# A change to a kernel

A Trainium2 kernel in Tile. Each change is traced through the code before it is run; then its result is given, and at the end why.

## The inputs

From the reference program:

~~~python
D_MODEL = 1024
BATCH = 1
SEQ = 512
DEPTH = 1
D_MIX = D_MODEL
N_HEADS = 8
N_KV_HEADS = 2
HEAD_DIM = 64
D_ATTN = N_HEADS * HEAD_DIM
D_KV = N_KV_HEADS * HEAD_DIM
WINDOW = 128
BLOCK = 128
D_GMLP = D_MIX - D_ATTN
CHUNK = 128
N_GMLP_GROUPS = 8
GMLP_GROUP_DIM = D_GMLP // N_GMLP_GROUPS
D_IN = D_ATTN + 2 * D_KV + 2 * D_GMLP
N_EXPERTS = 16
CAPACITY_FACTOR = 2
D_FF_EXPERT = 2816
EPS = 1e-6
MASK_VALUE = -1e30
kernel_name = "hymba_ec_hybrid_encoder_block"
_drawn_inputs = setup_inputs
def setup_inputs(seed: int = 0) -> dict:
    key = jax.random.key(seed)
    ks = jax.random.split(key, 24)
    nrm = jax.random.normal
    L, D = DEPTH, D_MODEL
    return {
        "x": nrm(ks[0], (BATCH, SEQ, D), jnp.float32),
        "c": nrm(ks[1], (BATCH, D), jnp.float32),
        "w_ada": nrm(ks[2], (L, D, 6 * D), jnp.float32) * (0.5 * D ** -0.5),
        "b_ada": 0.01 * nrm(ks[3], (L, 6 * D), jnp.float32),
        "norm_pre_mix": 1.0 + 0.1 * nrm(ks[4], (L, D), jnp.float32),
        "norm_post_mix": 1.0 + 0.1 * nrm(ks[5], (L, D), jnp.float32),
        "w_in": nrm(ks[6], (L, D, D_IN), jnp.float32) * D ** -0.5,
        "sink": 0.5 * nrm(ks[7], (L, N_HEADS), jnp.float32),
        "sgu_ln_g": 1.0 + 0.1 * nrm(ks[8], (L, D_GMLP), jnp.float32),
        "sgu_ln_b": 0.01 * nrm(ks[9], (L, D_GMLP), jnp.float32),
        "w_s": nrm(ks[10], (L, N_GMLP_GROUPS, CHUNK, CHUNK), jnp.float32) * CHUNK ** -0.5,
        "b_s": 1.0 + 0.1 * nrm(ks[11], (L, N_GMLP_GROUPS, CHUNK), jnp.float32),
        "norm_out_attn": 1.0 + 0.1 * nrm(ks[12], (L, D_ATTN), jnp.float32),
        "norm_out_gmlp": 1.0 + 0.1 * nrm(ks[13], (L, D_GMLP), jnp.float32),
        "w_out": nrm(ks[14], (L, D_MIX, D), jnp.float32) * D_MIX ** -0.5,
        "norm_pre_ffn": 1.0 + 0.1 * nrm(ks[15], (L, D), jnp.float32),
        "norm_post_ffn": 1.0 + 0.1 * nrm(ks[16], (L, D), jnp.float32),
        "w_router": nrm(ks[17], (L, D, N_EXPERTS), jnp.float32) * D ** -0.5,
        "w_gate": nrm(ks[18], (L, N_EXPERTS, D, D_FF_EXPERT), jnp.float32) * D ** -0.5,
        "w_up": nrm(ks[19], (L, N_EXPERTS, D, D_FF_EXPERT), jnp.float32) * D ** -0.5,
        "w_down": nrm(ks[20], (L, N_EXPERTS, D_FF_EXPERT, D), jnp.float32) * D_FF_EXPERT ** -0.5,
    }
def setup_inputs(seed=0):
    import zlib
    import numpy as np
    out = dict(_drawn_inputs(seed))
    spreads = {}
    factors = {'sink': 6.305, 'sgu_ln_b': 17.039}
    for name, (base, spread) in spreads.items():
        noise = np.random.default_rng([zlib.crc32(name.encode()), seed]).standard_normal(out[name].shape)
        drawn = base * np.exp(spread * noise) if base else spread * noise
        out[name] = __import__('jax').numpy.asarray(drawn.astype(out[name].dtype))
    for name, factor in factors.items():
        out[name] = (out[name] * factor).astype(out[name].dtype)
    return out
~~~

## The kernel

This version passes the check below. Parts that the changes do not touch are left out, as marked.

~~~python
from contextlib import ExitStack
import concourse.bass as bass
import concourse.tile as tile
from concourse import mybir
from concourse._compat import with_exitstack
F32 = mybir.dt.float32
F32R = mybir.dt.float32r
BF16 = mybir.dt.bfloat16
I32 = mybir.dt.int32
AF = mybir.ActivationFunctionType
OP = mybir.AluOpType
P = 128
S, D = 512, 1024
NB = S // P
KD = D // P
NH, NKV, HD = 8, 2, 64
DA = NH * HD
DKV = NKV * HD
DG = D - DA
NG = 8
DIN = DA + 2 * DKV + 2 * DG
NE = 16
FF = 2816
FH = FF // 2
CAP = 2 * S // NE
EPS = 1e-6
N1, N2 = 6, 3
RPAD = 248
_SET = dict(dynamic_dma_scratch_size=1024)
NJ = FH // P
LAG = 2
WPL = {0: 1, 1: 5, 2: 3, 3: 0}
ORDER = (0, 0, 0, 1, 2, 3)
SEQ = "d0 m1 q0 d1 m2 d2 m3 q1 d3 m4 q2 d4 m5 q3 d5 m6 q4 d6 m7 a0 q5 d7 a1 q6 a2 q7 a3"
U0 = 2
GS, RS = 20, 20
M3 = (10, 11, 12, 13, 15)
GV = 7
AE = (5, 11, 13)
YC = (10, 12, 14, 17)
HIP = (1, 3, 5, 7)
ZC = (7, 9, 11, 13)
XC = (13, 15, 17, 21)
OWS = (8, 9, 6, 7)
TINY = 2.0 ** -126
ALPHA = (2 / 3) ** 0.2
GUESS = 520466879.0
@with_exitstack
def encoder_block(ctx, tc, x, c, w_ada, b_ada, norm_pre_mix, norm_post_mix, w_in, sink, sgu_ln_g,
# ... lines 50 to 52 left out
    cp = ctx.enter_context(tc.tile_pool(name="cp", bufs=1))
    rs = ctx.enter_context(tc.tile_pool(name="rs", bufs=2))
    ps = ctx.enter_context(tc.tile_pool(name="ps", bufs=8, space=bass.MemoryType.PSUM))
    def phase(name, side, bufs=1):
        st = ExitStack()
        return st, st.enter_context(tc.tile_pool(name=name, bufs=bufs, side=side, reuse_waits="tile"))
# ... lines 59 to 61 left out
    def slot(shape, name="s"):
        return sl.tile([P] + shape, F32, name=name, tag="slot")
    def place(i, shape, dt, name):
        return cp.tile([P] + shape, dt, name=name, tag=f"place{i}")
    def bank(name="b"):
        return ps.tile([P, 512], F32, name=name, tag="bank")
    def rows_of(ap):
        return ap.rearrange("(k p) f -> p k f", p=P)
    def by_row(v):
        return v.rearrange("(k p) -> k p", p=P)
    prm = ea.tile([P, 2, P], F32, name="prm")
    prm2 = ea.tile([12, 2 * P], F32, name="prm2")
    col, prows = {}, {}
    def params(i, lst):
        row = 0
        for nm, ap, n in lst:
            nc.sync.dma_start(prm[row:row + n, i], ap)
            col[nm] = (i, row)
            row += n
        prows[i] = row
        return row
    np0 = params(0, (("c", by_row(c[0]), 8), ("ba", by_row(b_ada[0]), 48), ("npm", by_row(norm_pre_mix[0]), 8)))
    x_sb = cp.tile([P, NB, D], F32, name="x_sb")
# ... lines 85 to 96 left out
    def load_gu(s, i):
        lo = 1280 if s == "g" else 768
        t = slot([4, 512], name="wi") if i else place("gu".index(s), [4, 512], F32, "wi")
        nc.sync.dma_start(t, rows_of(w_in[0, i * 512:(i + 1) * 512, lo:lo + 512]))
        w_gu[s, i] = t
    def more_loads():
# ... lines 103 to 110 left out
        nsink = at.tile([P, NH], F32, name="nsink")
        nc.sync.dma_start(nsink, sink.to_broadcast([P, NH]))
        wr = cp.tile([P, KD, NE], F32, name="wr")
# ... lines 114 to 117 left out
        sgu = ea.tile([P, 2 * D], F32, name="sgu")
# ... lines 119 to 121 left out
    def load_wst():
        nonlocal wst
        wst = slot([NG, P], name="wst")
        nc.sync.dma_start(wst, w_s[0].rearrange("g t s -> t g s"))
    wsT = lng = lnb = wst = nsink = wr = None
    ident = cp.tile([P, P], F32, name="ident")
# ... lines 128 to 130 left out
    ones = cp.tile([P, 9], F32, name="ones")[:, 0:1]
    nc.gpsimd.memset(ones, 1.0)
    iota64 = cp.tile([P, CAP], F32, name="iota64")
    nc.gpsimd.iota(iota64, pattern=[[1, CAP]], base=0, channel_multiplier=0,
                   allow_small_or_imprecise_dtypes=True)
    before = cp.tile([P, 3 * P + S], BF16, name="before")
# ... lines 137 to 139 left out
    dist = at.tile([P, 3 * P], BF16, name="dist")
    qs = cp.tile([P, 4], F32, name="qs")
    for h in range(NH):
        nc.gpsimd.memset(qs[h // 4 * 64:h // 4 * 64 + 64, h % 4:h % 4 + 1], -HD ** -0.5 * 2.0 ** (h + 1))
    wsp = cp.tile([P, KD, 32], F32, name="wsp")
    nc.gpsimd.memset(wsp, 0.0)
    fold = cp.tile([P, NE], F32, name="fold")
    def t2k(shape, dt=F32, name="t2"):
        return ea.tile([P] + shape, dt, name=name, tag="t2", bufs=3)
    def make_dist():
        d, neg = t2k([3 * P]), t2k([3 * P])
        nc.gpsimd.iota(d, pattern=[[1, 3 * P]], base=-P, channel_multiplier=-1,
                       allow_small_or_imprecise_dtypes=True)
        nc.gpsimd.tensor_scalar(neg, d, -1.0, 0.0, op0=OP.mult, op1=OP.add)
        nc.vector.tensor_tensor(dist, d, neg, op=OP.max)
        nc.gpsimd.affine_select(out=dist, in_=dist, compare_op=OP.is_ge, fill=256e30, base=0,
                                pattern=[[1, 3 * P]], channel_multiplier=-1)
        nc.gpsimd.affine_select(out=dist, in_=dist, compare_op=OP.is_ge, fill=256e30, base=2 * P,
                                pattern=[[-1, 3 * P]], channel_multiplier=1)
    def rsqrt(dst, h, n):
        i = rs.tile([P, n], I32, name="rs_i", tag=f"rs_i{min(n, 2)}", bufs=2 if n == 1 else 1)
        nc.vector.tensor_scalar(i, h.bitcast(I32), -0.5, GUESS, op0=OP.mult, op1=OP.add)
        y = i.bitcast(F32)
        t = rs.tile([P, n], F32, name="rs_t", tag=f"rs_t{min(n, 2)}", bufs=2 if n == 1 else 1)
        def square():
            if n == 1:
                nc.vector.scalar_tensor_tensor(t, y, h, y, op0=OP.mult, op1=OP.mult)
            else:
                nc.vector.tensor_tensor(t, y, y, op=OP.mult)
                nc.vector.tensor_tensor(t, t, h, op=OP.mult)
        square()
        p = rs.tile([P, n], F32, name="rs_p", tag=f"rs_y{min(n, 2)}")
        nc.vector.scalar_tensor_tensor(p, t, 5 / 3 / ALPHA ** 2, t, op0=OP.add, op1=OP.mult)
        z = rs.tile([P, n], F32, name="rs_y", tag=f"rs_y{min(n, 2)}")
        nc.vector.scalar_tensor_tensor(z, p, 1.25 / ALPHA ** 4, y, op0=OP.add, op1=OP.mult)
        y = z
        square()
        nc.vector.scalar_tensor_tensor(dst, t, 1.5, y, op0=OP.add, op1=OP.mult)
    def sumsq(dst, src, junk):
        nc.scalar.activation(junk, src, AF.Square, accum_out=dst)
    pc = [cp.tile([P, n], F32, name=f"pc{i}") for i, n in enumerate((64, 64))]
    def pcol(nm, k, n=1):
        i, r = col[nm]
        return pc[i][:, r + k:r + k + n]
    def param_cols(i, n):
        p = bank("pp")
        nc.tensor.transpose(p[:, :n], prm[:n, i], ident[:n, :n])
        nc.vector.tensor_copy(pc[i][:, :n], p[:, :n])
    param_cols(0, np0)
    cs = cp.tile([P, 8], F32, name="cs")
    nc.scalar.activation(cs, pcol("c", 0, 8), AF.Exp, scale=-1.0)
    nc.vector.tensor_scalar(cs, cs, 1.0, None, op0=OP.add)
    nc.vector.reciprocal(cs, cs)
    nc.vector.tensor_tensor(cs, cs, pcol("c", 0, 8), op=OP.mult)
    nc.vector.tensor_scalar(pcol("ba", 8, 8), pcol("ba", 8, 8), 1.0, None, op0=OP.add)
    pp = cp.tile([P, 2, 12], F32, name="pp2")
    def pair_cols():
        p = bank("pp")
        for i in range(2):
            nc.tensor.transpose(p[:, i * 12:(i + 1) * 12], prm2[:, i::2], ident[:12, :12])
        nc.vector.tensor_copy(pp, p[:, :24].rearrange("p (i r) -> p i r", i=2))
        nc.vector.tensor_scalar(pp[:, :, 4:8], pp[:, :, 4:8], 1.0, None, op0=OP.add)
    junk = ea.tile([P, D], BF16, name="junk")
    ssx = cp.tile([P, NB], F32, name="ssx")
    rx = cp.tile([P, NB], F32, name="rx")
    xT = [place(i, [4, S], F32, "xT") for i in range(2)]
    rxb = ea.tile([P, S], F32, name="rxb")
    def x_cols(b):
        for i in range(2):
            p = bank()
            for k in range(4):
                kk = i * 4 + k
                nc.tensor.transpose(p[:, k * P:(k + 1) * P], x_sb[:, b, kk * P:(kk + 1) * P], ident)
            o, v = xT[i][:, :, b * P:(b + 1) * P], p.rearrange("p (k t) -> p k t", k=4)
            if b < NB - 1:
                nc.vector.tensor_copy(o, v)
            else:
                nc.scalar.activation(o, v, AF.Copy)
    def x_rsqrt(b0, b1):
        v = ssx[:, b0:b1]
        nc.vector.tensor_scalar(v, v, -0.5 / D, -0.5 * EPS, op0=OP.mult, op1=OP.add)
        rsqrt(rx[:, b0:b1], v, b1 - b0)
    def x_norm():
        p = bank("rxp")
        for b in range(NB):
            nc.tensor.transpose(p[:, b * P:(b + 1) * P], rx[:, b:b + 1].to_broadcast([P, P]), ident)
        nc.scalar.activation(rxb, p, AF.Copy)
    s1 = cp.tile([P, 8], F32, name="s1")
    sh1 = cp.tile([P, 8], F32, name="sh1")
    hhp = [place(i, [2, S], F32R, "hh") for i in "az"] + [place(3, [4, S], F32R, "hh")]
    hlp = [place(4 + i, [4, S], F32R, "hl") for i in range(2)]
    hh = [hhp[k // 2][:, k % 2] if k < 4 else hhp[2][:, k - 4] for k in range(KD)]
    hl = [hlp[k // 4][:, k % 4] for k in range(KD)]
    def mod_rows(pm, col, w, n, first, last):
        for j in range(4):
            o = pm[32 * j:32 * j + 32, :n]
            if len(w.shape) == 4:
                o = o.rearrange("p (q w) -> p q w", q=w.shape[2])
            nc.tensor.matmul(o, col.to_broadcast([P, 32]), w[:, j], start=first, stop=last, tile_position=(0, 32 * j))
    def mod_cols(rows, n):
        pt = bank("pt")
        for q in range(n // P):
            nc.tensor.transpose(pt[:, q * P:(q + 1) * P], rows[:, q * P:(q + 1) * P], ident)
        return pt[:, :n].rearrange("p (q j z) -> p q j z", j=4, z=32)[:, :, :, 0]
    def mod1_rows(k):
# ... lines 245 to 250 left out
        rows = rs.tile([P, P], F32, name="rows", bufs=1)
        nc.vector.tensor_copy(rows, pm[:, :P])
        m = mod_cols(rows, P)[:, 0]
        ms = rs.tile([P, 2], F32, name="ms")
        nc.vector.reduce_sum(ms, m.rearrange("p (s r) -> p s r", s=2), axis=mybir.AxisListType.X)
        mod1_end(k, ms[:, 0:1], ms[:, 1:2])
    def mod1_end(k, shift, scale):
        nc.vector.scalar_tensor_tensor(s1[:, k:k + 1], scale, pcol("ba", 8 + k), pcol("npm", k), op0=OP.add, op1=OP.mult)
        nc.vector.tensor_tensor(sh1[:, k:k + 1], shift, pcol("ba", k), op=OP.add)
    def modulate(k):
        hf = t2k([S])
        nc.vector.scalar_tensor_tensor(hf, xT[k // 4][:, k % 4], s1[:, k:k + 1], rxb, op0=OP.mult, op1=OP.mult)
        nc.scalar.activation(hh[k], hf, AF.Identity, bias=sh1[:, k:k + 1])
        nc.vector.scalar_tensor_tensor(hl[k], hf, sh1[:, k:k + 1], hh[k].bitcast(F32), op0=OP.add, op1=OP.subtract)
    def wparts():
        return (ea.tile([P, 640], F32R, name="wh", bufs=3), ea.tile([P, 640], F32R, name="wl", bufs=3))
    def split(hi, lo, src):
        nc.scalar.activation(hi, src, AF.Copy)
        nc.gpsimd.tensor_tensor(lo, src, hi.bitcast(F32), op=OP.subtract)
    def mm3(o, ah, al, bh, bl, start, stop):
        nc.tensor.matmul(o, ah, bh, start=start, stop=False)
        nc.tensor.matmul(o, ah, bl, start=False, stop=False)
        nc.tensor.matmul(o, al, bh, start=False, stop=stop)
    qkp = [bank("qkp") for _ in range(6)]
    def qkv(k):
        w = wq[k][1]
        wh, wl = wparts()
        vh, vl = wparts()
        split(wh[:, :512].rearrange("p (j g d) -> p g j d", g=2, j=4),
              wl[:, :512].rearrange("p (j g d) -> p g j d", g=2, j=4),
              w[:, :512].rearrange("p (g j d) -> p g j d", g=2, j=4))
        split(vh[:, :256], vl[:, :256], w[:, 512:])
        for m in range(6):
            h, l, c0 = (wh, wl, m * P) if m < 4 else (vh, vl, (m - 4) * P)
            mm3(qkp[m], h[:, c0:c0 + P], l[:, c0:c0 + P], hh[k], hl[k], k == 0, k == KD - 1)
    G0 = cp.tile([P, D], F32, name="G0")
    mods = cp.tile([P, 4, 8], F32, name="mods")
    g1c, sh2, s2, g2c = (mods[:, i] for i in range(4))
    rb = cp.tile([P, NE], F32, name="rb")
    acc = {}
    def mod2(i, kk):
        t = slot([2, D], name="ada2")
        nc.sync.dma_start(t, ada[:, 2 * kk:2 * kk + 2, 2 + i])
        if kk == 0:
            acc[i] = (ea if i < 2 else at).tile([P, D], F32, name="racc")
        for r in range(2):
            k = 2 * kk + r
            if k == 0:
                nc.vector.tensor_scalar(acc[i], t[:, r], cs[:, k:k + 1], None, op0=OP.mult)
            else:
                nc.vector.scalar_tensor_tensor(acc[i], t[:, r], cs[:, k:k + 1], acc[i], op0=OP.mult, op1=OP.add)
    def mod2_sum(i):
        pm = bank("pm2")
        pairs = i in (1, 2)
        mod_rows(pm, ones, acc[i].rearrange("p (j w q) -> p j q w", j=4, q=2) if pairs else
                 acc[i].rearrange("p (j w) -> p j w", j=4), 256, True, True)
        nc.scalar.activation(acc[i][:, :256], pm[:, :256], AF.Copy)
    def mod2_cols(i):
        if i < 2:
# ... lines 310 to 312 left out
        mv = mods[:, i].rearrange("p (j q) -> p q j", j=4)
        nc.vector.tensor_tensor(mv, m, pp[:, :, 4 * (i - 1):4 * i] if pairs else
                                pcol("ba", 16 + 8 * i, 8).rearrange("p (j q) -> p q j", j=4), op=OP.add)
        if i == 0:
            nc.vector.tensor_tensor(g1c, g1c, pcol("pom", 0, 8), op=OP.mult)
            spread(G0, g1c)
        elif i == 2:
            nc.vector.tensor_tensor(mv, mv, pp[:, :, 8:12], op=OP.mult)
            pb = bank("pb")
            for k in range(KD):
                mod_rows(pb, sh2[:, k:k + 1], wr[:, k:k + 1].to_broadcast([P, 4, NE]), NE, k == 0, k == KD - 1)
            nc.vector.tensor_scalar(rb, pb[:, :NE], -1.0, None, op0=OP.mult)
            nc.vector.scalar_tensor_tensor(wsp[:, :, :NE], wr, -1.0, s2.unsqueeze(2).to_broadcast([P, KD, NE]),
                                           op0=OP.mult, op1=OP.mult)
        elif i == 3:
            nc.vector.tensor_tensor(g2c, g2c, pcol("pof", 0, 8), op=OP.mult)
    def spread(dst, cols):
        for i in range(2):
            p = bank("spr")
            for k in range(4):
                kk = i * 4 + k
                nc.tensor.matmul(p[:, k * P:(k + 1) * P], cols[:, kk:kk + 1].to_broadcast([P, P]), ident,
                                 start=True, stop=True)
            nc.scalar.activation(dst[:, i * 512:(i + 1) * 512], p, AF.Copy)
    for b in range(NB):
        sumsq(ssx[:, b:b + 1], x_sb[:, b], junk)
        if b == NB - 1:
            x_rsqrt(0, NB)
        x_cols(b)
    def emit(what, k):
        if what == "m":
            mod1_rows(k)
        elif what == "d":
            modulate(k)
        elif what == "q":
            if k == KD - 1:
                for i in range(2):
                    p = bank()
                    for g in range(4):
                        nc.tensor.transpose(p[:, g * P:(g + 1) * P], wst[:, i * 4 + g], ident)
                    nc.scalar.activation(wsT[:, i * 4:(i + 1) * 4], p.rearrange("p (g t) -> p g t", g=4), AF.Copy)
            qkv(k)
            if k == 0:
# ... lines 356 to 360 left out
            elif k == 6:
                load_gu("g", 1)
        else:
            mod2(0, k)
    emit("m", 0)
# ... lines 366 to 370 left out
    pair_cols()
    nc.vector.tensor_scalar(nsink, nsink, -1.0, None, op0=OP.mult)
    nc.vector.tensor_tensor(fold, ident[:, 0:16], ident[:, 32:48], op=OP.add)
    for j in (2, 3):
        nc.vector.tensor_tensor(fold, fold, ident[:, 32 * j:32 * j + 16], op=OP.add)
    qk = at.tile([P, 5, S], F32, name="qk")
    qT, kT = qk[:, 0:4], qk[:, 4]
    nc.vector.tensor_copy(kT, qkp[4])
    for m in range(4):
        nc.scalar.activation(qT[:, m], qkp[m], AF.Copy, scale=qs[:, m:m + 1])
    v_sb = at.tile([P, NB, DKV], F32, name="v_sb")
    vT = t2k([S])
# ... lines 383 to 386 left out
    def attn_scores(n, j):
        k0, k1 = max(0, n - 1), min(NB, n + 2)
        w = (k1 - k0) * P
        off = (k0 - n + 1) * P
        pr = at.tile([P, 2, 3 * P + 1], F32, name="pr", bufs=LAG + 2)
        nc.gpsimd.tensor_copy(pr[:, :, w], nsink.rearrange("p (g j) -> p j g", j=4)[:, j])
        m = rs.tile([P, 2], F32, name="am", bufs=3)
        dn = rs.tile([P, 2], F32, name="dn", bufs=3)
        for g in range(2):
            h = g * 4 + j
            sp = bank("sp")
            nc.tensor.matmul(sp[:, :w], qT[g * 64:(g + 1) * 64, j, n * P:(n + 1) * P],
                             kT[g * 64:(g + 1) * 64, k0 * P:k1 * P], start=True, stop=True)
            nc.vector.tensor_tensor_reduce(out=pr[:, g, :w], in0=sp[:, :w], in1=dist[:, off:off + w],
                                           scale=2.0 ** -(h + 1), scalar=nsink[:, h:h + 1], op0=OP.add, op1=OP.min,
                                           accum_out=m[:, g:g + 1])
            nc.scalar.activation(pr[:, g, :w + 1], pr[:, g, :w + 1], AF.Exp, bias=m[:, g:g + 1], scale=-1.0,
                                 accum_out=dn[:, g:g + 1])
        nc.vector.reciprocal(dn, dn)
        for g in range(2):
            nc.gpsimd.tensor_scalar(pr[:, g, :w], pr[:, g, :w], dn[:, g:g + 1], 0.0, op0=OP.mult, op1=OP.add)
        probs[n, j] = pr
    pTs = {}
    def attn_out(n, j):
        k0, k1 = max(0, n - 1), min(NB, n + 2)
        nk = k1 - k0
        if j == 0 or (n, j) == (NB - 1, 2):
            po[n, j] = bank("po")
        else:
            po[n, j] = po[n, j - 1]
        for g in range(2):
            if j % 2 == 0:
                pTs[g] = at.tile([P, 3, 2, P], F32, name="pT", tag="pT", bufs=2)
            pt = bank("ptr")
            for i in range(nk):
                nc.tensor.transpose(pt[:, i * P:(i + 1) * P], probs[n, j][:, g, i * P:(i + 1) * P], ident)
            o, v = pTs[g][:, :nk, j % 2], pt[:, :nk * P].rearrange("p (i q) -> p i q", i=nk)
            if g:
                nc.vector.tensor_copy(o, v)
            else:
                nc.scalar.activation(o, v, AF.Copy)
        if j % 2:
            for i in range(nk):
                for g in range(2):
                    nc.tensor.matmul(po[n, j][g * HD:(g + 1) * HD, (j - 1) * P:(j + 1) * P],
                                     v_sb[:, k0 + i, g * HD:(g + 1) * HD], pTs[g][:, i].rearrange("p j q -> p (j q)"),
                                     start=(i == 0), stop=(i == nk - 1))
    mix = {}
    def mix_parts(b, i):
        if (b, i) not in mix:
            mix[b, i] = place("az"[i], [2, 4 * P], F32R, "mix")
        return mix[b, i][:, 0], mix[b, i][:, 1]
    sqs, pva = {}, {}
    rav = cp.tile([P, 3, NB], F32, name="rav")
    ra, rz, vg = (rav[:, i] for i in range(3))
    def attn_end(n, j0, j1):
        mh, ml = mix_parts(n, 0)
        c, p = slice(j0 * P, j1 * P), po[n, j0]
        nc.scalar.activation(mh[:, c], p[:, c], AF.Copy)
        nc.vector.tensor_tensor(ml[:, c], p[:, c], mh[:, c].bitcast(F32), op=OP.subtract)
        if j0 == 0:
            sqs[n] = at.tile([P, S], F32, name="sq") if n < NB - 1 else place("z", [S], F32, "sq")
        nc.scalar.activation(sqs[n][:, c], p[:, c], AF.Square)
    def attn_var(n):
        sq = sqs[n]
        p = bank("pva")
        for j in range(4):
            nc.tensor.matmul(p[:, 0:1], sq[:, j * P:(j + 1) * P], ones, start=(j == 0), stop=(j == 3))
        v = rs.tile([P, 1], F32, name="vv")
        nc.vector.tensor_scalar(v, p[:, 0:1], -0.5 / DA, -0.5 * EPS, op0=OP.mult, op1=OP.add)
        rsqrt(ra[:, n:n + 1], v, 1)
    def gate_norm():
        mv = rs.tile([P, NB, 2], F32, name="mv", bufs=1)
        for b in range(NB):
            st = rs.tile([P, 6], F32, name="st")
# ... lines 462 to 464 left out
        h = rs.tile([P, NB], F32, name="hv", bufs=1)
        nc.vector.tensor_scalar(h, mv[:, :, 1], EPS, -0.5, op0=OP.add, op1=OP.mult)
        r = rs.tile([P, NB], F32, name="rln", bufs=1)
# ... lines 468 to 471 left out
    def spatial():
        for g in range(0, NG, 2):
            pz = bank("pz")
            for r in range(2):
                nc.tensor.matmul(pz[:, r * 256:(r + 1) * 256], wsT[:, g + r], vn[:, :, (g + r) * 64:(g + r + 1) * 64],
                                 start=True, stop=True)
            for r in range(2):
                u = us[0][:, :, (g + r) * 64:(g + r + 1) * 64]
                nc.vector.scalar_tensor_tensor(u, pz[:, r * 256:(r + 1) * 256].rearrange("p (b c) -> p b c", b=NB),
                                               pcol("bs", g + r), u, op0=OP.add, op1=OP.mult)
    def gmlp_var():
        for b in range(NB):
            sumsq(vg[:, b:b + 1], us[0][:, b], ow.tile([P, S], BF16, name="jk"))
        nc.vector.tensor_scalar(vg, vg, -0.5 / DG, -0.5 * EPS, op0=OP.mult, op1=OP.add)
        rsqrt(rz, vg, NB)
    def gmlp_cols(b):
        z = us[0][:, b]
        p = bank("mx")
        for k in range(4):
            nc.tensor.transpose(p[:, k * P:(k + 1) * P], z[:, k * P:(k + 1) * P], ident)
        mh, ml = mix_parts(b, 1)
        nc.scalar.activation(mh, p, AF.Copy)
        nc.vector.tensor_tensor(ml, p, mh.bitcast(F32), op=OP.subtract)
    pacc = {}
    def unit(s, k):
        if k == 0:
            pacc[s] = [bank("p" + s) for _ in range(NB)]
        wh, wl = (w[:, :512] for w in wparts())
        split(wh, wl, w_gu[s, k // 4][:, k % 4])
        for b in range(NB):
            t = slice(b * P, (b + 1) * P)
            mm3(pacc[s][b], hh[k][:, t], hl[k][:, t], wh, wl, k == 0, k == KD - 1)
    def v_rows():
        pv = bank("pv")
        for b in range(NB):
            nc.tensor.transpose(pv[:, b * P:(b + 1) * P], vT[:, b * P:(b + 1) * P], ident)
        nc.vector.tensor_copy(v_sb.rearrange("p b d -> p (b d)"), pv)
    def gelu(s, dst):
        for b in range(NB):
            nc.scalar.activation(dst[:, b], pacc[s][b], AF.Gelu_apprx_tanh)
    for k in range(KD):
        unit("g", k)
        if k == 0:
            v_rows()
        mod2(1 + k // 4, k % 4)
        if k == 2:
            mod2_cols(0)
        if k in (0, 3):
            load_gu("u", k // 3)
    gelu("g", vn)
    for k in range(U0):
        unit("u", k)
        if k == 0:
            mod2_cols(1)
            gate_norm()
    wo = {}
    def out_weights(kk):
        t = slot([2, D], name="wo")
        if kk < 2:
            for g in range(2):
                r0 = g * 256 + kk * P
                nc.sync.dma_start(t[g * HD:(g + 1) * HD], w_out[0, r0:r0 + P, :].rearrange("(j d) f -> d j f", d=HD))
        else:
            nc.sync.dma_start(t, rows_of(w_out[0, kk * 256:(kk + 1) * 256, :]))
        for r in range(2):
            k = kk * 2 + r
            g = pcol("noa", k) if k < 4 else pcol("nog", k - 4)
            if k in WPL:
                w = place(WPL[k], [2, D], F32R, "wo")
                pieces = [(w[:, 0], w[:, 1], slice(0, D))]
                wo[k] = [(w[:, 0, c], w[:, 1, c]) for c in (slice(0, S), slice(S, D))]
            elif k < KD - 1:
                w = wz[k - 4]
                pieces = [(w[:, :D], w[:, D:2 * D], slice(0, D))]
                wo[k] = [(w[:, c:c + S], w[:, D + c:D + c + S]) for c in (0, S)]
            else:
                w = [t[:, 2 * D:2 * D + S] for t in wz] + [ow.tile([P, S], F32R, name="wz7")]
                wo[k] = [(w[0], w[1]), (w[2], w[3])]
                pieces = [(w[0], w[1], slice(0, S)), (w[2], w[3], slice(S, D))]
            for hi, lo, c in pieces:
                if k in HIP:
                    nc.gpsimd.tensor_scalar(hi, t[:, r, c], g, 0.0, op0=OP.mult, op1=OP.add)
                else:
                    nc.scalar.activation(hi, t[:, r, c], AF.Copy, scale=g)
                nc.vector.scalar_tensor_tensor(lo, t[:, r, c], g, hi.bitcast(F32), op0=OP.mult, op1=OP.subtract)
    aff = cp.tile([P, NB, NE], F32, name="aff")
    afs = cp.tile([P, NB, NE], F32, name="afs")
    r2 = cp.tile([P, NB], F32, name="r2")
    pyb, ty, ssy = {}, {}, {}
    def project(b, hf, k0, k1):
        i = k0 // 4
        if k0 % 4 == 0:
            pyb[b, i, hf] = bank("py")
        p = pyb[b, i, hf]
        mh, ml = mix_parts(b, i)
        for k in range(k0, k1):
            wh, wl = wo[k][hf]
            t = slice(k % 4 * P, (k % 4 + 1) * P)
            mm3(p, mh[:, t], ml[:, t], wh, wl, k % 4 == 0, k % 4 == 3)
    def project_z(b, hf):
        project(b, hf, 4, KD)
        ty[b, hf] = ow.tile([P, S], F32, name="ty", bufs=2) if hf else us[0][:, b]
        nc.scalar.activation(ty[b, hf], pyb[b, 1, hf], AF.Copy, scale=rz[:, b:b + 1])
    def residual(b, hf):
        if hf == 0:
            ssy[b] = rs.tile([P, 2], F32, name="ss")
        ss, t = ssy[b], ty[b, hf]
        nc.vector.scalar_tensor_tensor(t, pyb[b, 0, hf], ra[:, b:b + 1], t, op0=OP.mult, op1=OP.add)
        sumsq(ss[:, hf:hf + 1], t, ow.tile([P, S], BF16, name="jk"))
        if b == NB - 1:
            ty[b, hf] = us[0][:, hf]
        nc.vector.tensor_tensor(ty[b, hf], t, G0[:, hf * 512:(hf + 1) * 512], op=OP.mult)
        if hf == 0:
            nc.vector.tensor_scalar(ss[:, 0:1], ss[:, 0:1], -0.5 / D, -0.5 * EPS, op0=OP.mult, op1=OP.add)
            return
        v = rs.tile([P, 1], F32, name="vv")
        nc.vector.scalar_tensor_tensor(v, ss[:, 1:2], -0.5 / D, ss[:, 0:1], op0=OP.mult, op1=OP.add)
        r = rs.tile([P, 1], F32, name="rr", bufs=4)
        rsqrt(r, v, 1)
        for h in range(2):
            xb = x_sb[:, b, h * 512:(h + 1) * 512]
            done["x2"] = nc.vector.scalar_tensor_tensor(xb, ty[b, h], r, xb, op0=OP.mult, op1=OP.add)
    done = {}
    def keep_warm(m, n):
        with tc.issue_after(m.ins):
            p = bank("warm")
            for _ in range(n):
                nc.tensor.matmul(p, before[:, :P], before[:, :S], start=True, stop=True)
    hTs, lts = {}, {}
    def x2_cols(b):
        xb = x_sb[:, b]
        jk = ow.tile([P, S], BF16, name="jk")
        hTs[b] = hT = ow.tile([P, KD, P], F32, name="hT")
        ss = rs.tile([P, 2], F32, name="ss", tag="ss2")
        for i in range(2):
            sumsq(ss[:, i:i + 1], xb[:, i * S:(i + 1) * S], jk)
        for i in range(2):
            p = bank("ph")
            for k in range(4):
                c0 = (2 * i + k // 2) * 2 * P
                nc.tensor.transpose(p[:, k * P:(k + 1) * P], xb[:, c0 + k % 2:c0 + 2 * P:2], ident)
            pv = p.rearrange("p (k t) -> p k t", k=4)
            if i:
                nc.vector.tensor_copy(hT[:, 4:8], pv)
            else:
                nc.scalar.activation(hT[:, 0:4], pv, AF.Copy)
        nc.vector.tensor_scalar(ss[:, 0:1], ss[:, 0:1], -0.5 / D, -0.5 * EPS, op0=OP.mult, op1=OP.add)
        v = rs.tile([P, 1], F32, name="vv")
        nc.vector.scalar_tensor_tensor(v, ss[:, 1:2], -0.5 / D, ss[:, 0:1], op0=OP.mult, op1=OP.add)
        rsqrt(r2[:, b:b + 1], v, 1)
    def logits(b):
        hT = hTs[b]
        pl = bank("pl")
        for r in range(2):
            for j in range(4):
                nc.tensor.matmul(pl[32 * j:32 * j + 32, :P], wsp[:, 4 * r + j], hT[:, 4 * r + j], start=(r == 0),
                                 stop=(r == 1), tile_position=(0, 32 * j))
        lts[b] = rs.tile([P, P], F32, name="rows", bufs=1)
        nc.scalar.activation(lts[b], pl[:, :P], AF.Copy)
    def affinity(b):
        pl2 = bank("pl2")
        m = nc.tensor.matmul(pl2[:, :NE], lts[b], fold, start=True, stop=True)
        if b == NB - 1:
            keep_warm(m, 6)
        lg = rs.tile([P, NE], F32, name="lg")
        nc.vector.scalar_tensor_tensor(lg, pl2[:, :NE], r2[:, b:b + 1], rb, op0=OP.mult, op1=OP.add)
        mx = rs.tile([P, 1], F32, name="mx")
        m = nc.vector.tensor_reduce(mx, lg, axis=mybir.AxisListType.X, op=OP.min)
        sm = rs.tile([P, 1], F32, name="sm")
        nc.scalar.activation(lg, lg, AF.Exp, bias=mx, scale=-1.0, accum_out=sm)
        if b == NB - 1:
            rank_part(1, m)
        nc.vector.reciprocal(sm, sm)
        m = nc.vector.tensor_scalar(afs[:, b], lg, sm, 2.0 ** 24, op0=OP.mult, op1=OP.mult)
        if b == NB - 1:
            rank_part(2, m)
        nc.vector.tensor_scalar(aff[:, b], lg, sm, None, op0=OP.mult)
    us.append(place(4, [NB, DG], F32, "us"))
    todo, ow, closeO, closeW, s2p, wz = {}, None, None, None, None, []
    def at_step(i, *fs):
        todo.setdefault(i, []).extend(fs)
    def swap():
        nonlocal ow, closeO, s2p, closeW
        closeE.close()
        closeW, s2p = phase("s2p", "left", N2)
        closeO, ow = phase("outw", "left")
        wz.extend(s2p.tile([P, FF], F32R, name="wz", tag="slot") for _ in range(3))
    for k in range(U0, KD):
        at_step(k - U0, (unit, "u", k))
    at_step(4, (mod2_sum, 2))
    at_step(5, (mod2_cols, 2))
    at_step(KD - U0, (gelu, "u", us[0]), (spatial,), (swap,))
    at_step(GV, (gmlp_var,))
    for k in range(4):
# ... lines 666 to 669 left out
    for n in range(NB):
# ... lines 671 to 673 left out
        if n < NB - 1:
# ... lines 675 to 677 left out
            at_step(AE[n], (attn_end, n, 0, 4))
        else:
            at_step(y0 - 1, (attn_end, n, 0, 2))
            at_step(y0, (attn_end, n, 2, 4), (project, n, 0, 0, 2), (attn_var, n), (project, n, 1, 0, 2))
            at_step(y0 + 1, (project, n, 0, 2, 4), (project, n, 1, 2, 4))
            at_step(y0 + 2, (residual, n, 0))
            at_step(y0 + 3, (residual, n, 1))
        for i, f in enumerate(((x2_cols, n), (logits, n), (affinity, n))):
            at_step(XC[n] + i, f)
    def gate2():
        nonlocal t3, G1
        t3 = place(3, [2048], F32, "ex")
        G1 = t3[:, D:]
        spread(G1, g2c)
    def rank_cols():
        p, r = bank("rt"), rs.tile([P, NB], F32, name="part", bufs=1)
        for b in range(NB - 1):
            nc.tensor.transpose(p[:, b * P:(b + 1) * P], afs[:, b, 0:1].to_broadcast([P, P]), ident)
        part.extend((p, r))
        rank_part(0, done["x2"])
    def rank_part(b, m):
        p, r = part
        o = (NB - 1 - b) * P
        with tc.issue_after(m.ins):
            nc.vector.scalar_tensor_tensor(us[0][:, 2 + b % 2, :3 * P], p[:, :3 * P], afs[:, b, 0:1], before[:, o:o + 3 * P],
                                           op0=OP.subtract, op1=OP.is_gt, accum_out=r[:, b:b + 1])
    t3 = G1 = None
    part = []
    at_step(GS, (gate2,))
    at_step(RS, (rank_cols,))
    for i in range(4 * NB + LAG + 8):
        if i < 16:
            attn_scores(i // 4, i % 4)
        if LAG <= i < LAG + 16:
            attn_out((i - LAG) // 4, (i - LAG) % 4)
        for f, *a in todo.get(i, ()):
            f(*a)
        if i == LAG + 15:
            closeA.close()
    for c in (closeO, closeW, closeS):
        c.close()
    wp = [ctx.enter_context(tc.tile_pool(name=f"w{i}", bufs=n, side=side, reuse_waits="tile"))
          for i, (n, side) in enumerate(((3, "left"), (1, "left"), (1, "right"), (1, "left")))]
    w4 = ctx.enter_context(tc.tile_pool(name="w4", bufs=1, side="right", reuse_waits="tile"))
    w5 = ctx.enter_context(tc.tile_pool(name="w5", bufs=1, side="right", reuse_waits="tile"))
    nch = [0]
    CH = 2 * FF
    def chunk(ap, shape=(2 * FF,), cuts=(0, 2 * FF)):
        i = nch[0] % len(ORDER)
        nch[0] += 1
        n = ORDER[i]
        t = wp[n].tile([P, 2 * FF + RPAD] if n == 2 else [P] + list(shape), F32, name="w", tag="slot")
        if n == 2:
            t = t[:, :shape[0]]
        for c0, c1 in zip(cuts, cuts[1:]):
            nc.sync.dma_start(t[:, c0:c1], ap[:, c0:c1])
        return t
    t0 = place(4, [2048], F32, "ex")
    t2, t4 = (place(i, [2 * S], F32, "ex") for i in "az")
# ... lines 737 to 741 left out
    XS, GC, OT, Y, rk = {}, {}, {}, [], {}
    def ranks(e, p, dst, rows, c0, c1, junk):
        for b in rows:
            o = (NB - 1 - b) * P
            nc.vector.scalar_tensor_tensor(junk[:, :c1 - c0], p[:, c0:c1], afs[:, b, e:e + 1],
                                           before[:, o + c0:o + c1], op0=OP.subtract, op1=OP.is_gt,
                                           accum_out=dst[:, b:b + 1])
            yield b
    def aff_rows(e, p, blocks):
        for b in blocks:
            m = nc.tensor.transpose(p[:, b * P:(b + 1) * P], afs[:, b, e:e + 1].to_broadcast([P, P]), ident)
        return m
    def route(e):
        rk[e] = rank = rs.tile([P, NB], F32, name="rank")
        def pick(b):
            nc.vector.tensor_scalar(ohr[:, b], iota64, rank[:, b:b + 1], r2[:, b:b + 1], op0=OP.is_equal, op1=OP.mult)
# ... lines 758 to 789 left out
    def route_back(e):
# ... lines 791 to 797 left out
        gc = rs.tile([P, 1], F32, name="gc")
# ... lines 799 to 806 left out
    NW = [512, 512, FH - 1024]
    CUTS = (0, FH + 512, 2 * FH + 1024, 2 * FF)
    MORD = (0, 2, 1, 3)
    def in_places(ap):
        out = []
        for i, (c0, c1) in zip((0, 1, 5), zip(CUTS, CUTS[1:])):
            t = place(i, [2048], F32, "w")
            nc.sync.dma_start(t[:, :c1 - c0], ap[:, c0:c1])
            out.append((t, c0, c1))
        return out
    def pair(w, e, j):
        return w[0, e, MORD[j] * 2 * P:(MORD[j] + 1) * 2 * P, :].rearrange("(p i) f -> p (i f)", i=2)
    def loads(e, w):
        for j in range(4):
            yield [(chunk(pair(w, e, j)), 0, 2 * FF)]
    def first_loads():
# ... lines 823 to 825 left out
        t = w4.tile([P, FF], F32, name="w")
# ... lines 827 to 829 left out
        for t in (w5.tile([P, FH - 1024], F32, name="w"), G0, hid):
# ... lines 831 to 834 left out
        u.append([(chunk(pair(w_up, 0, 3)), 0, 2 * FF)])
        return iter(g), iter(u)
    def up_proj(e, its):
        pb = [bank("pf") for _ in range(3)]
        for j, parts in enumerate(its):
            for i in range(2):
                for n in range(3):
                    for h in range(2):
                        o = i * FF + h * FH + n * 512
                        t, c0 = next((t, c0) for t, c0, c1 in parts if c0 <= o < c1)
                        nc.tensor.matmul(pb[n][h * 64:(h + 1) * 64, :NW[n]], XS[e][:, 2 * MORD[j] + i],
                                         t[:, o - c0:o - c0 + NW[n]], start=(j == 0 and i == 0),
                                         stop=(j == 3 and i == 1))
        return pb
    hT = oe = None
    def hidden(e, between):
        nonlocal hT, oe
        gates, ups = first if e == 0 else (loads(e, w_gate), loads(e, w_up))
        pg = up_proj(e, gates)
        for n in range(3):
            nc.scalar.activation(hid[:, n * 512:n * 512 + NW[n]], pg[n][:, :NW[n]], AF.Silu)
        between()
        pu = up_proj(e, ups)
        if e == 0:
            t1 = place(5, [2048], F32, "ex")
            hT, oe = t1[:, :FH].rearrange("p (j t) -> p j t", j=NJ), t1[:, 1536:2048]
        for n in range(3):
            hs = hid[:, n * 512:n * 512 + NW[n]]
            nc.vector.tensor_tensor(hs, pu[n][:, :NW[n]], hs, op=OP.mult)
        hv = hid.rearrange("p (c j) -> p j c", j=NJ)
        for j0 in range(0, NJ, 4):
            n = min(4, NJ - j0)
            p = bank("pht")
            for j in range(n):
                nc.tensor.transpose(p[:, j * P:(j + 1) * P], hv[:, j0 + j], ident)
            nc.scalar.activation(hT[:, j0:j0 + n], p.rearrange("p (j t) -> p j t", j=4)[:, :n], AF.Copy)
    def y_part(b, h):
        return Y[b // 2][:, b % 2, h * 512:(h + 1) * 512]
    def expert(e, between):
        hidden(e, between)
        pd = bank("pd")
        down(e, pd)
        nc.vector.tensor_scalar(oe, pd, GC[e], None, op0=OP.mult)
        if e == 0:
            Y.extend(place(i, [2, D], F32, "y") for i in range(2))
        for b in range(NB):
            for dh in range(2):
                p = bank("pys")
                nc.tensor.matmul(p, OT[e][dh * 64:(dh + 1) * 64, b * P:(b + 1) * P], oe[dh * 64:(dh + 1) * 64, :],
                                 start=True, stop=True)
                yb = y_part(b, dh)
                if e == 0:
                    nc.vector.tensor_copy(yb, p)
                else:
                    nc.vector.tensor_tensor(yb, p, yb, op=OP.add)
    def down(e, pd, pieces=1):
        nk = NJ * D // CH
        for h in range(2):
            wd = w_down[0, e, h * FH:(h + 1) * FH, :].rearrange("(p j) d -> p (j d)", j=NJ)
            for q in range(nk):
                n = pieces if h else 1
                cuts = [min(CH, -(-CH // 512 // n) * 512 * i) for i in range(n + 1)]
                t = chunk(wd[:, q * CH:(q + 1) * CH], (CH,), cuts)
                for o in range(0, CH, 512):
                    j, dh = divmod((q * CH + o) // 512, 2)
                    nc.tensor.matmul(pd[dh * 64:(dh + 1) * 64, :], hT[:, j, h * CAP:(h + 1) * CAP], t[:, o:o + 512],
                                     start=(h == 0 and j == 0), stop=(h == 1 and j == NJ - 1))
    def last_expert(e):
        gap = t0[:, FH:1536]
        gt = gap[:, 0:2 * NB].rearrange("p (b n) -> p b n", n=2)
# ... lines 905 to 909 left out
        def between():
            nc.vector.tensor_tensor(oh, iota64.unsqueeze(1).to_broadcast([P, NB, CAP]),
                                    rk[e].unsqueeze(2).to_broadcast([P, NB, CAP]), op=OP.is_equal)
            nc.gpsimd.tensor_copy(oh2, oh.unsqueeze(2).to_broadcast([P, NB, 2, CAP]))
            nc.vector.tensor_copy(gt[:, :, 0], aff[:, :, e])
            pg = bank("pgc")
            for b in range(NB):
                nc.tensor.matmul(pg[:, 0:2], oh2[:, b].rearrange("p a c -> p (a c)"), gt[:, b],
                                 start=(b == 0), stop=(b == NB - 1))
            nc.vector.tensor_copy(tg, pg[:, 0:2])
            nc.vector.tensor_copy(fd, tg[:, 1:2])
            nc.vector.tensor_scalar(fd[64:], tg[64:, 1:2], 1.0, None, op0=OP.add)
            nc.vector.tensor_copy(idx, fd)
            for dst, src in ((Yc, lambda b, c: Y[b // 2][:, b % 2, c]), (Xc, lambda b, c: x_sb[:, b, c])):
                pc_ = bank("pcr")
                for b in range(NB):
                    for h in range(2):
                        nc.tensor.matmul(pc_[h * CAP:(h + 1) * CAP, :], oh[:, b], src(b, slice(h * S, (h + 1) * S)),
                                         start=(b == 0), stop=(b == NB - 1))
                nc.scalar.activation(dst, pc_, AF.Copy)
            for h in range(2):
                nc.gpsimd.tensor_copy(G1c[h * 64:(h + 1) * 64], G1[h * 64:(h + 1) * 64, h * S:(h + 1) * S])
                nc.vector.tensor_tensor(fold2[:, h * 64:(h + 1) * 64], ident[:, :64], ident[:, 64:], op=OP.add)
            ssf = rs.tile([P, 2, NB], F32, name="ssf")
            for b in range(NB):
                for h in range(2):
                    sumsq(ssf[:, h, b:b + 1], y_part(b, h), scr)
            v = rs.tile([P, NB], F32, name="vf")
            nc.vector.tensor_tensor(v, ssf[:, 0], ssf[:, 1], op=OP.add)
            nc.vector.tensor_scalar(v, v, -0.5 / D, -0.5 * EPS, op0=OP.mult, op1=OP.add)
            r = rs.tile([P, NB], F32, name="rf")
            rsqrt(r, v, NB)
            for b in range(NB):
                f = Y[b // 2][:, b % 2]
                nc.gpsimd.tensor_tensor(f, f, G1, op=OP.mult)
                nc.vector.scalar_tensor_tensor(f, f, r[:, b:b + 1], x_sb[:, b], op0=OP.mult, op1=OP.add)
        hidden(e, between)
        pd = bank("pd")
# ... lines 948 to 952 left out
        ss = rs.tile([P, 1], F32, name="ss", tag="ss1")
# ... lines 954 to 957 left out
        v = rs.tile([P, 1], F32, name="vv")
        nc.vector.tensor_scalar(v, pv[:, 0:1], -0.5 / D, -0.5 * EPS, op0=OP.mult, op1=OP.add)
        r = rs.tile([P, 1], F32, name="rr", bufs=4)
# ... lines 961 to 969 left out
_INS = ['x', 'c', 'w_ada', 'b_ada', 'norm_pre_mix', 'norm_post_mix', 'w_in', 'sink', 'sgu_ln_g', 'sgu_ln_b',
        'w_s', 'b_s', 'norm_out_attn', 'norm_out_gmlp', 'w_out', 'norm_pre_ffn', 'norm_post_ffn', 'w_router',
        'w_gate', 'w_up', 'w_down']
_OUTS = [((1, 512, 1024), 'float32')]
def kernel(**inputs):
# ... lines 975 to 981 left out
    for name in _INS:
        a = _np.ascontiguousarray(inputs[name])
        arrays[f"in_{name}_dram"] = a
        args.append(nc.dram_tensor(f"in_{name}_dram", a.shape, _mybir.dt.from_np(a.dtype), kind="ExternalInput").ap())
    for i, (shape, dtype) in enumerate(_OUTS):
        dt = _mybir.dt.from_np(_np.dtype(dtype))
        args.append(nc.dram_tensor(f"out_{i}_dram", shape, dt, kind="ExternalOutput").ap())
# ... lines 989 to 994 left out
~~~

## The check

Each version is built for the chip and then run in the instruction-level simulator with its race detector on. The run must end, and the outputs must be finite and agree with the reference within bounds. A version can fail by a data race, a semaphore race, a deadlock, NaN or inf, wrong values, a read of memory that it has not written, or a refusal by the build. The simulator fills memory that was never written with NaN and refuses most reads of bytes that still belong to an earlier tile. Tile gives a tile its slot at its first write; tiles of one tag take their slots in the order in which the code first writes them, while other ready work may be reordered; a deadlock over slots is found when the kernel is built.

## Change 1, to the kernel above

~~~diff
--- before.py
+++ after.py
@@ -1,4 +1,4 @@
-from contextlib import ExitStack
+from contextlib import ExitStack, nullcontext
 import concourse.bass as bass
 import concourse.tile as tile
 from concourse import mybir
@@ -176,7 +176,7 @@
         square()
         nc.vector.scalar_tensor_tensor(dst, t, 1.5, y, op0=OP.add, op1=OP.mult)
     def sumsq(dst, src, junk):
-        nc.scalar.activation(junk, src, AF.Square, accum_out=dst)
+        return nc.scalar.activation(junk, src, AF.Square, accum_out=dst)
     pc = [cp.tile([P, n], F32, name=f"pc{i}") for i, n in enumerate((64, 64))]
     def pcol(nm, k, n=1):
         i, r = col[nm]
@@ -187,7 +187,7 @@
         nc.vector.tensor_copy(pc[i][:, :n], p[:, :n])
     param_cols(0, np0)
     cs = cp.tile([P, 8], F32, name="cs")
-    nc.scalar.activation(cs, pcol("c", 0, 8), AF.Exp, scale=-1.0)
+    done = {"exp": nc.scalar.activation(cs, pcol("c", 0, 8), AF.Exp, scale=-1.0)}
     nc.vector.tensor_scalar(cs, cs, 1.0, None, op0=OP.add)
     nc.vector.reciprocal(cs, cs)
     nc.vector.tensor_tensor(cs, cs, pcol("c", 0, 8), op=OP.mult)
@@ -326,14 +326,15 @@
                                            op0=OP.mult, op1=OP.mult)
         elif i == 3:
             nc.vector.tensor_tensor(g2c, g2c, pcol("pof", 0, 8), op=OP.mult)
-    def spread(dst, cols):
+    def spread(dst, cols, after=None):
         for i in range(2):
             p = bank("spr")
             for k in range(4):
                 kk = i * 4 + k
                 nc.tensor.matmul(p[:, k * P:(k + 1) * P], cols[:, kk:kk + 1].to_broadcast([P, P]), ident,
                                  start=True, stop=True)
-            nc.scalar.activation(dst[:, i * 512:(i + 1) * 512], p, AF.Copy)
+            with tc.issue_after(after.ins) if after else nullcontext():
+                nc.scalar.activation(dst[:, i * 512:(i + 1) * 512], p, AF.Copy)
     for b in range(NB):
         sumsq(ssx[:, b:b + 1], x_sb[:, b], junk)
         if b == NB - 1:
@@ -400,8 +401,9 @@
             nc.vector.tensor_tensor_reduce(out=pr[:, g, :w], in0=sp[:, :w], in1=dist[:, off:off + w],
                                            scale=2.0 ** -(h + 1), scalar=nsink[:, h:h + 1], op0=OP.add, op1=OP.min,
                                            accum_out=m[:, g:g + 1])
-            nc.scalar.activation(pr[:, g, :w + 1], pr[:, g, :w + 1], AF.Exp, bias=m[:, g:g + 1], scale=-1.0,
-                                 accum_out=dn[:, g:g + 1])
+            with tc.issue_after(done["gelu"].ins) if "gelu" in done else nullcontext():
+                done["exp"] = nc.scalar.activation(pr[:, g, :w + 1], pr[:, g, :w + 1], AF.Exp, bias=m[:, g:g + 1],
+                                                   scale=-1.0, accum_out=dn[:, g:g + 1])
         nc.vector.reciprocal(dn, dn)
         for g in range(2):
             nc.gpsimd.tensor_scalar(pr[:, g, :w], pr[:, g, :w], dn[:, g:g + 1], 0.0, op0=OP.mult, op1=OP.add)
@@ -507,8 +509,11 @@
             nc.tensor.transpose(pv[:, b * P:(b + 1) * P], vT[:, b * P:(b + 1) * P], ident)
         nc.vector.tensor_copy(v_sb.rearrange("p b d -> p (b d)"), pv)
     def gelu(s, dst):
-        for b in range(NB):
-            nc.scalar.activation(dst[:, b], pacc[s][b], AF.Gelu_apprx_tanh)
+        with tc.issue_after(done["exp"].ins) if s == "u" else nullcontext():
+            for b in range(NB):
+                m = nc.scalar.activation(dst[:, b], pacc[s][b], AF.Gelu_apprx_tanh)
+        if s == "u":
+            done["gelu"] = m
     for k in range(KD):
         unit("g", k)
         if k == 0:
@@ -577,7 +582,7 @@
             ssy[b] = rs.tile([P, 2], F32, name="ss")
         ss, t = ssy[b], ty[b, hf]
         nc.vector.scalar_tensor_tensor(t, pyb[b, 0, hf], ra[:, b:b + 1], t, op0=OP.mult, op1=OP.add)
-        sumsq(ss[:, hf:hf + 1], t, ow.tile([P, S], BF16, name="jk"))
+        done["sq"] = sumsq(ss[:, hf:hf + 1], t, ow.tile([P, S], BF16, name="jk"))
         if b == NB - 1:
             ty[b, hf] = us[0][:, hf]
         nc.vector.tensor_tensor(ty[b, hf], t, G0[:, hf * 512:(hf + 1) * 512], op=OP.mult)
@@ -591,7 +596,6 @@
         for h in range(2):
             xb = x_sb[:, b, h * 512:(h + 1) * 512]
             done["x2"] = nc.vector.scalar_tensor_tensor(xb, ty[b, h], r, xb, op0=OP.mult, op1=OP.add)
-    done = {}
     def keep_warm(m, n):
         with tc.issue_after(m.ins):
             p = bank("warm")
@@ -688,11 +692,12 @@
         nonlocal t3, G1
         t3 = place(3, [2048], F32, "ex")
         G1 = t3[:, D:]
-        spread(G1, g2c)
+        spread(G1, g2c, done["sq"])
     def rank_cols():
         p, r = bank("rt"), rs.tile([P, NB], F32, name="part", bufs=1)
         for b in range(NB - 1):
-            nc.tensor.transpose(p[:, b * P:(b + 1) * P], afs[:, b, 0:1].to_broadcast([P, P]), ident)
+            m = nc.tensor.transpose(p[:, b * P:(b + 1) * P], afs[:, b, 0:1].to_broadcast([P, P]), ident)
+        keep_warm(m, 5)
         part.extend((p, r))
         rank_part(0, done["x2"])
     def rank_part(b, m):
@@ -708,9 +713,9 @@
     for i in range(4 * NB + LAG + 8):
         if i < 16:
             attn_scores(i // 4, i % 4)
-        if LAG <= i < LAG + 16:
-            attn_out((i - LAG) // 4, (i - LAG) % 4)
-        for f, *a in todo.get(i, ()):
+        outs = [(attn_out, (i - LAG) // 4, (i - LAG) % 4)] if LAG <= i < LAG + 16 else []
+        work = todo.get(i, [])
+        for f, *a in work + outs if i < KD - U0 else outs + work:
             f(*a)
         if i == LAG + 15:
             closeA.close()
@@ -853,7 +858,8 @@
         pg = up_proj(e, gates)
         for n in range(3):
             nc.scalar.activation(hid[:, n * 512:n * 512 + NW[n]], pg[n][:, :NW[n]], AF.Silu)
-        between()
+        if e:
+            between()
         pu = up_proj(e, ups)
         if e == 0:
             t1 = place(5, [2048], F32, "ex")
@@ -873,7 +879,7 @@
     def expert(e, between):
         hidden(e, between)
         pd = bank("pd")
-        down(e, pd)
+        down(e, pd, between=None if e else between)
         nc.vector.tensor_scalar(oe, pd, GC[e], None, op0=OP.mult)
         if e == 0:
             Y.extend(place(i, [2, D], F32, "y") for i in range(2))
@@ -887,11 +893,13 @@
                     nc.vector.tensor_copy(yb, p)
                 else:
                     nc.vector.tensor_tensor(yb, p, yb, op=OP.add)
-    def down(e, pd, pieces=1):
+    def down(e, pd, pieces=1, between=None):
         nk = NJ * D // CH
         for h in range(2):
             wd = w_down[0, e, h * FH:(h + 1) * FH, :].rearrange("(p j) d -> p (j d)", j=NJ)
             for q in range(nk):
+                if between and h and q == 0:
+                    between()
                 n = pieces if h else 1
                 cuts = [min(CH, -(-CH // 512 // n) * 512 * i) for i in range(n + 1)]
                 t = chunk(wd[:, q * CH:(q + 1) * CH], (CH,), cuts)
~~~

### Trace

1. The diff, hunk by hunk.
- Import of `nullcontext`.
- `sumsq` returns its instruction.
- `done` is created early, at the `cs` Exp.
- `spread` takes `after`, which orders its two ScalarE copies.
- The `attn_scores` Exp is queued after `done["gelu"]` once that exists, and is recorded as `done["exp"]`.
- `gelu("u")` is queued after `done["exp"]` and recorded.
- `residual` records `done["sq"]`; the late `done = {}` goes.
- `gate2` passes `done["sq"]`; `rank_cols` gains `keep_warm(m, 5)`, one more tile of tag "bank".
- The step loop runs `work + outs` for `i < KD - U0` and `outs + work` after that.
- `hidden` calls `between()` only for `e` non-zero; for expert 0 it moves into `down`, before the chunk with h = 1, q = 0.

2. Names. Is every key of `done` set before use? `done["exp"]` is set when `cs` is traced. `gelu("g")` uses `nullcontext()`, and `gelu("u")` comes at step 6, after `done["exp"]` exists. `done["sq"]` is read by `gate2` at `GS` = 20. With `YC[3]` = 17, and y0 presumably taken from it on an omitted line, `residual(3, 0)` is at 19 and `residual(3, 1)` at 20, and even earlier blocks set the key. `done["x2"]` is still written into the same dictionary, and `rank_part` runs later. `done` is a closure variable defined before any call. The names close.

3. The issue edges. Can they form a cycle on ScalarE? At step 6 `attn_scores(1, 2)` traces its Exps without an edge, because "gelu" is not yet in `done`. `gelu("u")` then follows the last of those. From step 7 on each Exp follows the last Gelu. Each edge points from a later traced instruction to an earlier one on the same engine. The data of the step 6 Exp are `sp`, `dist` and `nsink`, none of which needs the u Gelu. Tight bank use is the other route to a cycle: `pacc["u"]` holds 4 of 8 banks until Gelu, one `po` is live, which leaves 3 for `sp`, `ptr` and the mod2 banks. Each `sp` is drained by a VectorE instruction that needs no Gelu, so those 3 keep turning. No cycle appears here.

4. The reordered loop. `KD - U0` is 8 - 2 = 6, so steps 0 to 5 run `work` before `outs`.
- i = 0: work is `unit("u", 2)` plus any entry on omitted lines; `outs` is empty since `LAG` = 2.
- i = 2: `unit("u", 4)`, then `attn_out(0, 0)`, which creates `po[0, 0]`.
- i = 3: `unit("u", 5)`, then `attn_out(0, 1)`.
- i = 4: `unit("u", 6)`, `mod2_sum(2)`, then `attn_out(0, 2)`.
- i = 5: `unit("u", 7)`, `mod2_cols(2)`, and the block entry, then `attn_out(0, 3)`.
- i = 6: `attn_out(1, 0)` first, then gelu, spatial, swap.
- i = 17: `attn_out(3, 3)` first, then the block 3 work.

5. Does any entry at steps 0 to 5 consume what `attn_out` of the same step makes? The printed line is `at_step(AE[n], (attn_end, n, 0, 4))` with `AE = (5, 11, 13)`, so `attn_end(0, 0, 4)` is in `todo[5]`. Since 5 < 6, it is now traced before `attn_out((5 - 2) // 4, (5 - 2) % 4)` = `attn_out(0, 3)`.

6. What has been written into the `po` tile by then? `attn_out` multiplies only under `if j % 2:`, into columns `(j - 1) * P:(j + 1) * P`. Trip j = 1 at step 3 writes columns 0 to 255. Trip j = 3 writes 256 to 511, and that is the trip still to come. j = 0 and j = 2 write nothing into `po`.

7. What does `attn_end(0, 0, 4)` read? `c = slice(0, 512)` and `p = po[0, 0]`, so `nc.scalar.activation(mh[:, c], p[:, c], AF.Copy)` reads all 512 columns; the VectorE subtract and the ScalarE Square read the same. Could the tracker delay the read until `attn_out(0, 3)` has written? Dependencies come from accesses already traced, so the later matmul becomes a write after this read and waits for it. The read therefore depends on columns 0 to 255 only, and 256 to 511 have no writer in this tile.

8. Does something else fill that half? `po[0, 0]` is one tile shared by `po[0, 1]`, `po[0, 2]` and `po[0, 3]`, by the branch `po[n, j] = po[n, j - 1]`; the special case `(NB - 1, 2)` concerns block 3 only. The matmul of j = 1 with `start=True` clears written bits over the bank and leaves the other data alone, as the Trainium skill says on PSUM, so nothing initialises columns 256 to 511. All eight banks have been used long before (six `qkp`, `pv`, `pacc["g"]`), so those bytes still belong to an earlier tile, and the simulator refuses such a read. In the old order `attn_out(0, 3)` came first within step 5, which is the line that closed this before.

9. The other blocks. Block 1: `attn_out(1, 3)` at 9, end at 11. Block 2: at 13, end at 13, but `outs + work` applies there. Block 3 is also past step 6. Only block 0 is hit.

10. `keep_warm(m, 5)` reads `before[:, :P]` and `before[:, :S]`, inside its 3 * 128 + 512 = 896 columns; its output is a 512-column fp32 bank, exactly 2 KiB. `m` is the last transpose, on TensorE, so the edge is well formed. This closes.

11. The moved `between`. For expert 0 it runs between the two halves of `down`, with `pd` open in its own bank. `OT[0]`, `GC[0]` and `Y` are used after `down`; `route` and `route_back` are partly left out, so their PSUM and place use is not judged. Expert 15 still gets it in `hidden`, since `e` is non-zero, and `down` has `between=None` as its default.

12. Weighing. The names, ScalarE edges and warm matmuls hold as far as they are printed. The fault at step 5 lies in the traced order, so it holds on every schedule: `attn_end(0, 0, 4)` takes the upper half of the `po` bank before `attn_out(0, 3)` has made it. The read of bytes that still belong to an earlier tile should be met first, well before any wrong value could reach the output. The forecast is a refused read.

Verdict before the run: it reads memory that it has not written, or goes out of bounds (chance of passing: 3 in 100).

### Result

The version read memory that it had not written, or went out of bounds.

~~~text
RuntimeError: Attempt to read data for psum tensor po_1153 (id: 58) accessed memory that's potentially conflicting with
  - pg_774 (line 67, id: 40)
~~~

## Trying a fix

Steps 5 to 8 found this fault: po_1153 is the tile of block 0 whose columns 256 to 511 lack a writer, and pg_774, from `unit("g", k)`, is the earlier tile still owning those bytes. `attn_end` must follow `attn_out(0, 3)`; the other step 5 work need not.

~~~diff
--- before.py
+++ after.py
@@ -716,5 +716,6 @@
         outs = [(attn_out, (i - LAG) // 4, (i - LAG) % 4)] if LAG <= i < LAG + 16 else []
         work = todo.get(i, [])
-        for f, *a in work + outs if i < KD - U0 else outs + work:
+        cut = next((j for j, w in enumerate(work) if w[0] is attn_end), len(work)) if i < KD - U0 else 0
+        for f, *a in work[:cut] + outs + work[cut:]:
             f(*a)
         if i == LAG + 15:
~~~

At step 5 `unit("u", 7)` and `mod2_cols(2)` still come before `attn_out(0, 3)`, while `attn_end` and anything listed behind it now come after, so all 512 columns of `po` are written before the read. Steps 0 to 4 and 6 onward keep the change's order. No tile is added. The risk is what the early stop hid: the moved `between` of expert 0, whose scratch rests on left-out lines, and the new ScalarE edges. A pass is likelier than not. Chance of passing: 77 in 100.

The patched version passed the check.

The pass confirms that tracing `attn_end(0, 0, 4)` behind `attn_out(0, 3)` removes the refused read, and that nothing hidden behind it fails the check; the patched version was not run on a chip. The patch cures the fault. It gives up the new order only for `attn_end` and any entry listed behind it at step 5. The moved `between` and the ScalarE edges passed only together with the rest, so neither is proven alone.

## Why change 1 failed

The deciding rule, no read of bytes that belong to an earlier tile, comes from the check and the message; the missing writer comes from the code. In the original kernel the call of `attn_out` stood before the `todo` loop and protected the read. A chip would be harmed too (not run): the Trainium skill's page on PSUM says that `first_mm` clears written bits and not data, so half of `mix[0, 0]`, block 0's attention part, would come from stale data.

The trace in hindsight. The forecast before the run was right. Steps 5 to 7 decided it and hold, by the order of the two calls and by the columns each touches; step 8 named the earlier-tile refusal that the message shows. Recounted: `attn_out(0, 3)` falls at step 5 of the loop, `attn_out(1, 3)` at 9 with its end at 11, `attn_out(2, 3)` at 13, and `before` has 896 columns. Step 2 rested on left-out lines for `y0`, and step 11 left `route` and `route_back` unjudged. The patched version keeps the issue edges, `keep_warm(m, 5)` and the moved `between`, so together these pass the check in the simulator.

To carry over. When a change reorders calls within a software-pipelined step, list every entry scheduled at each affected step and check that none reads bytes of a tile which a call now placed after it was meant to write first. For a PSUM tile filled in column halves, check which trip writes each half.
